# Completion ranks of the half rows of the output projection, used for semaphore waits

A Trainium2 kernel in raw Bass, reviewed for correctness before it was run.

## The reference

~~~python
import math
import jax, jax.numpy as jnp
from jax import lax
import numpy as np
D_MODEL = 1024
BATCH = 1
SEQ = 512
DEPTH = 1
Q_BLOCK = 128
EPS = 1e-6
MLA_HEADS = 8
MLA_Q_LORA = 384
MLA_KV_LORA = 256
MLA_NOPE = 128
MLA_ROPE = 64
MLA_V = 128
ROPE_BASE = 10000.0
DSA_HEADS = 8
DSA_HEAD_DIM = 128
IDX_HEADS = 8
IDX_DIM = 64
DSA_TOPK_MAX = 256
NSA_HEADS = 8
NSA_GROUPS = 2
NSA_HEAD_DIM = 128
CMP_STRIDE = 16
CMP_LEN = 2 * CMP_STRIDE
CMP_HIDDEN = 256
SEL_BLOCK = 64
SEL_COUNT = 16
WINDOW = 512
REL_BUCKETS = 32
REL_MAX_DIST = 128
REL_HEADS = DSA_HEADS + NSA_HEADS
MEM_LEN = 256
CROSS_HEADS = 4
CROSS_HEAD_DIM = D_MODEL // CROSS_HEADS
D_FF = 4 * D_MODEL
N_BRANCH = 3
BRANCH_WIDTH = D_MODEL
NORM_PRE_MIX, NORM_POST_MIX, NORM_PRE_CROSS, NORM_MEM, NORM_POST_CROSS, NORM_PRE_MLP, NORM_POST_MLP = 0, 1, 2, 3, 4, 5, 6
N_NORMS = 7
IN_WIDTHS = (
    MLA_Q_LORA, MLA_KV_LORA, MLA_ROPE,
    DSA_HEADS * DSA_HEAD_DIM, DSA_HEADS * DSA_HEAD_DIM, DSA_HEADS * DSA_HEAD_DIM,
    IDX_HEADS * IDX_DIM, IDX_DIM, IDX_HEADS,
    NSA_HEADS * NSA_HEAD_DIM,
    NSA_GROUPS * NSA_HEAD_DIM, NSA_GROUPS * NSA_HEAD_DIM,
    NSA_GROUPS * NSA_HEAD_DIM, NSA_GROUPS * NSA_HEAD_DIM,
    NSA_GROUPS * NSA_HEAD_DIM, NSA_GROUPS * NSA_HEAD_DIM,
    3 * NSA_HEADS,
    N_BRANCH * D_MODEL,
)
D_IN = sum(IN_WIDTHS)
kernel_name = 'hybrid_mla_dsa_nsa_gated_block'
def split_cols(p):
    offs = np.cumsum(IN_WIDTHS)[:-1].tolist()
    return jnp.split(p, offs, axis=-1)
def rmsnorm(x, g):
    xf = x.astype(jnp.float32)
    y = xf * lax.rsqrt(jnp.mean(xf * xf, axis=-1, keepdims=True) + EPS)
    return (y * g.astype(jnp.float32)).astype(x.dtype)
def masked_softmax(s, mask):
    s = jnp.where(mask, s.astype(jnp.float32), -jnp.inf)
    m = jnp.max(s, axis=-1, keepdims=True)
    m = jnp.where(jnp.isfinite(m), m, 0.0)
    p = jnp.exp(s - m)
    d = jnp.sum(p, axis=-1, keepdims=True)
    return p / jnp.where(d > 0, d, 1.0)
def rel_bucket(dist):
    n = jnp.maximum(dist, 0)
    exact = REL_BUCKETS // 2
    nf = jnp.maximum(n, 1).astype(jnp.float32)
    log_b = exact + (jnp.log(nf / exact) / math.log(REL_MAX_DIST / exact) * (REL_BUCKETS - exact)).astype(jnp.int32)
    return jnp.where(n < exact, n, jnp.minimum(log_b, REL_BUCKETS - 1))
def rope(x, cos, sin):
    x1, x2 = jnp.split(x.astype(jnp.float32), 2, axis=-1)
    return jnp.concatenate([x1 * cos - x2 * sin, x2 * cos + x1 * sin], axis=-1).astype(x.dtype)
def sweep_query_blocks(fn, seq):
    out = lax.map(fn, jnp.arange(seq // Q_BLOCK))
    return jax.tree_util.tree_map(
        lambda a: jnp.moveaxis(a, 0, 1).reshape((a.shape[1], seq) + a.shape[3:]), out)
def mla(q_lat, kv_lat, k_rope, positions, q_norm, kv_norm, w_uq, w_ukv):
    B, S, _ = q_lat.shape
    q = (rmsnorm(q_lat, q_norm) @ w_uq).reshape(B, S, MLA_HEADS, MLA_NOPE + MLA_ROPE)
    kv = (rmsnorm(kv_lat, kv_norm) @ w_ukv).reshape(B, S, MLA_HEADS, MLA_NOPE + MLA_V)
    q_nope, q_rope = q[..., :MLA_NOPE], q[..., MLA_NOPE:]
    k_nope, v = kv[..., :MLA_NOPE], kv[..., MLA_NOPE:]
    inv_freq = ROPE_BASE ** (-jnp.arange(0, MLA_ROPE, 2, dtype=jnp.float32) / MLA_ROPE)
    ang = positions.astype(jnp.float32)[..., None] * inv_freq
    cos, sin = jnp.cos(ang), jnp.sin(ang)
    q_rope = rope(q_rope, cos[:, :, None], sin[:, :, None])
    k_rope = rope(k_rope, cos, sin)
    scale = (MLA_NOPE + MLA_ROPE) ** -0.5
    kpos = jnp.arange(S)
    def block(i):
        t0 = i * Q_BLOCK
        qn = lax.dynamic_slice_in_dim(q_nope, t0, Q_BLOCK, axis=1)
        qr = lax.dynamic_slice_in_dim(q_rope, t0, Q_BLOCK, axis=1)
        s = jnp.einsum('bthd,bshd->bhts', qn, k_nope) + jnp.einsum('bthr,bsr->bhts', qr, k_rope)
        t = t0 + jnp.arange(Q_BLOCK)
        p = masked_softmax(s * scale, kpos[None, :] <= t[:, None]).astype(v.dtype)
        return jnp.einsum('bhts,bshd->bthd', p, v)
    return sweep_query_blocks(block, S).reshape(B, S, MLA_HEADS * MLA_V)
def dsa(q, k, v, iq, ik, iw, tab):
    B, S, _ = q.shape
    q = q.reshape(B, S, DSA_HEADS, DSA_HEAD_DIM)
    k = k.reshape(B, S, DSA_HEADS, DSA_HEAD_DIM)
    v = v.reshape(B, S, DSA_HEADS, DSA_HEAD_DIM)
    iq = iq.reshape(B, S, IDX_HEADS, IDX_DIM)
    topk = min(DSA_TOPK_MAX, S // 4)
    scale = DSA_HEAD_DIM ** -0.5
    kpos = jnp.arange(S)
    gather = jax.vmap(lambda arr, ids: arr[ids])
    def block(i):
        t0 = i * Q_BLOCK
        t = t0 + jnp.arange(Q_BLOCK)
        qb = lax.dynamic_slice_in_dim(q, t0, Q_BLOCK, axis=1)
        iqb = lax.dynamic_slice_in_dim(iq, t0, Q_BLOCK, axis=1)
        iwb = lax.dynamic_slice_in_dim(iw, t0, Q_BLOCK, axis=1)
        score = jnp.einsum('bth,bths->bts', iwb, jax.nn.relu(jnp.einsum('bthd,bsd->bths', iqb, ik)))
        score = jnp.where(kpos[None, :] <= t[:, None], score.astype(jnp.float32), -jnp.inf)
        _, idx = lax.top_k(score, topk)
        valid = idx <= t[None, :, None]
        kg = gather(k, idx)
        vg = gather(v, idx)
        bias = tab[rel_bucket(t[None, :, None] - idx)]
        s = jnp.einsum('bthd,btkhd->bhtk', qb, kg) * scale + jnp.transpose(bias, (0, 3, 1, 2))
        p = masked_softmax(s, valid[:, None]).astype(v.dtype)
        return jnp.einsum('bhtk,btkhd->bthd', p, vg)
    return sweep_query_blocks(block, S).reshape(B, S, DSA_HEADS * DSA_HEAD_DIM)
def nsa(q, kc, vc, ks, vs, kw, vw, gate, cmp_pos, cmp_w1, cmp_w2, tab):
    B, S, _ = q.shape
    G, HG, dk = NSA_GROUPS, NSA_HEADS // NSA_GROUPS, NSA_HEAD_DIM
    q = q.reshape(B, S, G, HG, dk)
    scale = dk ** -0.5
    t_all = jnp.arange(S)
    def compress(a, pos, w1, w2):
        a = a.reshape(B, S // CMP_STRIDE, CMP_STRIDE, G, dk)
        blocks = jnp.concatenate([a[:, :-1], a[:, 1:]], axis=2) + pos[None, None, :, None, :]
        nc_ = blocks.shape[1]
        flat = jnp.transpose(blocks, (0, 1, 3, 2, 4)).reshape(B, nc_, G, CMP_LEN * dk)
        return jax.nn.gelu(flat @ w1) @ w2
    k_cmp = compress(kc, cmp_pos[0], cmp_w1[0], cmp_w2[0])
    v_cmp = compress(vc, cmp_pos[1], cmp_w1[1], cmp_w2[1])
    nc = S // CMP_STRIDE - 1
    c_start = jnp.arange(nc) * CMP_STRIDE
    cmask = (c_start + CMP_LEN - 1)[None, :] <= t_all[:, None]
    p_c = masked_softmax(jnp.einsum('btghd,bcgd->bghtc', q, k_cmp) * scale, cmask)
    o_c = jnp.einsum('bghtc,bcgd->btghd', p_c.astype(v_cmp.dtype), v_cmp)
    ns = S // SEL_BLOCK
    j = jnp.arange(ns)
    j_start = j * SEL_BLOCK
    overlap = ((c_start[:, None] < j_start[None, :] + SEL_BLOCK) &
               (c_start[:, None] + CMP_LEN > j_start[None, :])).astype(jnp.float32)
    imp = jnp.einsum('bghtc,cj->bgtj', p_c, overlap)
    blk_t = t_all // SEL_BLOCK
    forced = (j[None, :] == 0) | (j[None, :] == blk_t[:, None]) | (j[None, :] == blk_t[:, None] - 1)
    imp = jnp.where(forced, jnp.inf, imp)
    imp = jnp.where(j_start[None, :] > t_all[:, None], -jnp.inf, imp)
    n_sel = min(SEL_COUNT, ns)
    _, sel_idx = lax.top_k(imp, n_sel)
    ks_blocks = jnp.transpose(ks.reshape(B, ns, SEL_BLOCK, G, dk), (0, 3, 1, 2, 4))
    vs_blocks = jnp.transpose(vs.reshape(B, ns, SEL_BLOCK, G, dk), (0, 3, 1, 2, 4))
    gather_blocks = jax.vmap(jax.vmap(lambda blk, ids: blk[ids]))
    pad = ((0, 0), (WINDOW, 0), (0, 0), (0, 0))
    kw_pad = jnp.pad(kw.reshape(B, S, G, dk), pad)
    vw_pad = jnp.pad(vw.reshape(B, S, G, dk), pad)
    tab_g = jnp.transpose(tab.reshape(REL_BUCKETS, G, HG), (1, 0, 2))
    g_idx = jnp.arange(G)[None, :, None, None]
    n_keys_sel = n_sel * SEL_BLOCK
    def block(i):
        t0 = i * Q_BLOCK
        tq = t0 + jnp.arange(Q_BLOCK)
        qb = lax.dynamic_slice_in_dim(q, t0, Q_BLOCK, axis=1)
        idx = lax.dynamic_slice_in_dim(sel_idx, t0, Q_BLOCK, axis=2)
        kg = gather_blocks(ks_blocks, idx).reshape(B, G, Q_BLOCK, n_keys_sel, dk)
        vg = gather_blocks(vs_blocks, idx).reshape(B, G, Q_BLOCK, n_keys_sel, dk)
        kpos = (idx[..., None] * SEL_BLOCK + jnp.arange(SEL_BLOCK)).reshape(B, G, Q_BLOCK, n_keys_sel)
        dist = tq[None, None, :, None] - kpos
        bias = tab_g[g_idx, rel_bucket(dist)]
        s = jnp.einsum('btghd,bgtkd->bghtk', qb, kg) * scale + jnp.transpose(bias, (0, 1, 4, 2, 3))
        p = masked_softmax(s, (dist >= 0)[:, :, None]).astype(vg.dtype)
        o_s = jnp.einsum('bghtk,bgtkd->btghd', p, vg)
        kwin = lax.dynamic_slice_in_dim(kw_pad, t0, WINDOW + Q_BLOCK, axis=1)
        vwin = lax.dynamic_slice_in_dim(vw_pad, t0, WINDOW + Q_BLOCK, axis=1)
        spos = t0 - WINDOW + jnp.arange(WINDOW + Q_BLOCK)
        wd = tq[:, None] - spos[None, :]
        wmask = (wd >= 0) & (wd < WINDOW) & (spos[None, :] >= 0)
        wbias = jnp.transpose(tab_g[:, rel_bucket(wd)], (0, 3, 1, 2))[None]
        s_w = jnp.einsum('btghd,bsgd->bghts', qb, kwin) * scale + wbias
        p_w = masked_softmax(s_w, wmask).astype(vwin.dtype)
        o_w = jnp.einsum('bghts,bsgd->btghd', p_w, vwin)
        return o_s, o_w
    o_s, o_w = sweep_query_blocks(block, S)
    gt = jax.nn.sigmoid(gate.reshape(B, S, 3, G, HG))[..., None]
    o = gt[:, :, 0] * o_c + gt[:, :, 1] * o_s + gt[:, :, 2] * o_w
    return o.reshape(B, S, NSA_HEADS * dk)
def cross_attn(h, m, wq, wkv, wo):
    B, S, _ = h.shape
    q = (h @ wq).reshape(B, S, CROSS_HEADS, CROSS_HEAD_DIM)
    kv = (m @ wkv).reshape(B, m.shape[1], 2, CROSS_HEADS, CROSS_HEAD_DIM)
    k, v = kv[:, :, 0], kv[:, :, 1]
    s = jnp.einsum('bthd,bmhd->bhtm', q, k) * CROSS_HEAD_DIM ** -0.5
    p = jax.nn.softmax(s.astype(jnp.float32), axis=-1).astype(v.dtype)
    return jnp.einsum('bhtm,bmhd->bthd', p, v).reshape(B, S, D_MODEL) @ wo
def setup_inputs(seed: int = 0) -> dict:
    key = jax.random.key(seed)
    ks = jax.random.split(key, 20)
    f32 = jnp.float32
    def nrm(k, shape):
        return jax.random.normal(k, shape, f32)
    def w(k, shape, fan_in):
        return nrm(k, shape) * fan_in ** -0.5
    dk = NSA_HEAD_DIM
    return {
        'x': nrm(ks[0], (BATCH, SEQ, D_MODEL)),
        'mem': nrm(ks[1], (BATCH, MEM_LEN, D_MODEL)),
        'positions': jnp.tile(jnp.arange(SEQ, dtype=jnp.int32)[None, :], (BATCH, 1)),
        'rel_bias': 0.5 * nrm(ks[2], (REL_BUCKETS, REL_HEADS)),
        'norm_gains': 1.0 + 0.05 * nrm(ks[3], (DEPTH, N_NORMS, D_MODEL)),
        'w_in': w(ks[4], (DEPTH, D_MODEL, D_IN), D_MODEL),
        'mla_q_norm': 1.0 + 0.05 * nrm(ks[5], (DEPTH, MLA_Q_LORA)),
        'mla_kv_norm': 1.0 + 0.05 * nrm(ks[6], (DEPTH, MLA_KV_LORA)),
        'mla_w_uq': w(ks[7], (DEPTH, MLA_Q_LORA, MLA_HEADS * (MLA_NOPE + MLA_ROPE)), MLA_Q_LORA),
        'mla_w_ukv': w(ks[8], (DEPTH, MLA_KV_LORA, MLA_HEADS * (MLA_NOPE + MLA_V)), MLA_KV_LORA),
        'nsa_cmp_pos': 0.5 * nrm(ks[9], (DEPTH, 2, CMP_LEN, dk)),
        'nsa_cmp_w1': w(ks[10], (DEPTH, 2, CMP_LEN * dk, CMP_HIDDEN), CMP_LEN * dk),
        'nsa_cmp_w2': w(ks[11], (DEPTH, 2, CMP_HIDDEN, dk), CMP_HIDDEN),
        'w_branch': w(ks[12], (DEPTH, N_BRANCH, BRANCH_WIDTH, D_MODEL), BRANCH_WIDTH),
        'w_out': w(ks[13], (DEPTH, D_MODEL, D_MODEL), D_MODEL),
        'cross_wq': w(ks[14], (DEPTH, D_MODEL, D_MODEL), D_MODEL),
        'cross_wkv': w(ks[15], (DEPTH, D_MODEL, 2 * D_MODEL), D_MODEL),
        'cross_wo': w(ks[16], (DEPTH, D_MODEL, D_MODEL), D_MODEL),
        'mlp_w1': w(ks[17], (DEPTH, D_MODEL, D_FF), D_MODEL),
        'mlp_w2': w(ks[18], (DEPTH, D_FF, D_MODEL), D_FF),
    }
def reference(x, mem, positions, rel_bias, norm_gains, w_in, mla_q_norm, mla_kv_norm,
              mla_w_uq, mla_w_ukv, nsa_cmp_pos, nsa_cmp_w1, nsa_cmp_w2, w_branch, w_out,
              cross_wq, cross_wkv, cross_wo, mlp_w1, mlp_w2):
    B, S, _ = x.shape
    tab_dsa = rel_bias[:, :DSA_HEADS]
    tab_nsa = rel_bias[:, DSA_HEADS:]
    for l in range(DEPTH):
        g = norm_gains[l]
        h = rmsnorm(x, g[NORM_PRE_MIX])
        (mla_q_lat, mla_kv_lat, mla_k_rope, dsa_q, dsa_k, dsa_v, idx_q, idx_k, idx_w,
         nsa_q, nsa_kc, nsa_vc, nsa_ks, nsa_vs, nsa_kw, nsa_vw, nsa_gate, branch_gate) = split_cols(h @ w_in[l])
        o_a = mla(mla_q_lat, mla_kv_lat, mla_k_rope, positions, mla_q_norm[l], mla_kv_norm[l],
                  mla_w_uq[l], mla_w_ukv[l])
        o_b = dsa(dsa_q, dsa_k, dsa_v, idx_q, idx_k, idx_w, tab_dsa)
        o_c = nsa(nsa_q, nsa_kc, nsa_vc, nsa_ks, nsa_vs, nsa_kw, nsa_vw, nsa_gate,
                  nsa_cmp_pos[l], nsa_cmp_w1[l], nsa_cmp_w2[l], tab_nsa)
        gates = jax.nn.sigmoid(branch_gate.reshape(B, S, N_BRANCH, D_MODEL))
        merged = (gates[:, :, 0] * (o_a @ w_branch[l, 0]) +
                  gates[:, :, 1] * (o_b @ w_branch[l, 1]) +
                  gates[:, :, 2] * (o_c @ w_branch[l, 2]))
        x = x + rmsnorm(merged @ w_out[l], g[NORM_POST_MIX])
        h = rmsnorm(x, g[NORM_PRE_CROSS])
        m = rmsnorm(mem, g[NORM_MEM])
        x = x + rmsnorm(cross_attn(h, m, cross_wq[l], cross_wkv[l], cross_wo[l]), g[NORM_POST_CROSS])
        h = rmsnorm(x, g[NORM_PRE_MLP])
        x = x + rmsnorm(jnp.square(jax.nn.relu(h @ mlp_w1[l])) @ mlp_w2[l], g[NORM_POST_MLP])
    return x
_drawn_inputs = setup_inputs
def setup_inputs(seed=0):
    import zlib
    import numpy as np
    out = dict(_drawn_inputs(seed))
    spreads = {}
    factors = {'mla_q_norm': 3.792, 'mla_kv_norm': 2.708}
    for name, (base, spread) in spreads.items():
        noise = np.random.default_rng([zlib.crc32(name.encode()), seed]).standard_normal(out[name].shape)
        drawn = base * np.exp(spread * noise) if base else spread * noise
        out[name] = __import__('jax').numpy.asarray(drawn.astype(out[name].dtype))
    for name, factor in factors.items():
        out[name] = (out[name] * factor).astype(out[name].dtype)
    return out
~~~

## The kernel before

This version deadlocked:

~~~text
DeadlockException: Deadlock detected!
simulate(): machine quiescent with 11 timeline(s) still parked — deadlock:
  core 0 I-11732: parked on SemWait { wait: SyncWait { sync_type: semaphore, id: 175, ant_name: Some("row_squares0"), wait_mode: sem_ge_imm, wait_value: Some(9), wait_reg: None }, receive_overhead_ns: 7 }
  core 0 I-11734: parked on DeviceAcquire { device: Engine { engine: DVE, component: WAIT_STAGE }, role: OTHER, parts: DeviceParts { mask: 65535, mode: 0 } }
  core 0 I-11736: parked on DeviceAcquire { device: Engine { engine: DVE, component: WAIT_STAGE }, role: OTHER, parts: DeviceParts { mask: 65535, mode: 0 } }
  core 0 I-11738: parked on DeviceAcquire { device: Engine { engine: DVE, component: WAIT_STAGE }, role: OTHER, parts: DeviceParts { mask: 65535, mode: 0 } }
  core 0 I-11740: parked on DeviceAcquire { device: Engine { engine: DVE, component: WAIT_STAGE }, role: OTHER, parts: DeviceParts { mask: 65535, mode: 0 } }
  core 0 I-12527: parked on SemWait { wait: SyncWait { sync_type: semaphore, id: 196, ant_name: Some("hidden_low_again0"), wait_mode: sem_ge_imm, wait_value: Some(4), wait_reg: None }, receive_overhead_ns: 8 }
  core 0 I-347: parked on SemWait { wait: SyncWait { sync_type: semaphore, id: 117, ant_name: Some("slab_low_ready"), wait_mode: sem_ge_imm, wait_value: Some(124), wait_reg: None }, receive_overhead_ns: 0 }
[cut]
~~~

Parts that the change does not touch are left out, as marked.

~~~python
from contextlib import ExitStack
import numpy as np
import concourse.bass as bass
import concourse.mybir as mybir
F32 = mybir.dt.float32
F32R = mybir.dt.float32r
I32 = mybir.dt.int32
ALU = mybir.AluOpType
ACT = mybir.ActivationFunctionType
AX = mybir.AxisListType.X
P = 128
T = 512
NT = T // P
D = 1024
KD = D // P
EPS = 1e-6
NEG = -1e30
FILL = -3e38
TOPK = 128
DQ, DKV, ROPE = 384, 256, 64
MLA_SCALE = (128 + ROPE) ** -0.5
HEAD_SCALE = 128 ** -0.5
CROSS_SCALE = 256 ** -0.5
MEM = 256
NC = T // 16 - 1
FF = 4 * D
SW = 256
GROUPS = D // SW
WIDTHS = (DQ, DKV, ROPE, D, D, D, 512, 64, 8, D, 256, 256, 256, 256, 256, 256, 24, 3 * D)
COLS = [sum(WIDTHS[:i]) for i in range(len(WIDTHS))]
(C_LAT, _, _, C_DQ, C_DK, C_DV, C_IQ, C_IK, _, C_NQ, C_KC, C_VC, C_KS, C_VS, C_KW, C_VW, C_NG,
 C_BG) = COLS
TRI = [P * sum(range(1, i + 1)) for i in range(NT)]
UNIT = P * NT * (NT + 1) // 2
# ... lines 35 to 54 left out
def layer(nc, a, out):
    ctx = ExitStack()
    KB = 1024
# ... lines 58 to 60 left out
    def sem(name):
        return ctx.enter_context(nc.semaphore(name))
    with ctx:
# ... lines 64 to 104 left out
        FLAT = 32 * 2 * NC
# ... lines 106 to 120 left out
        XN = at("residual_rows", [P, NT, D], 186)
# ... lines 122 to 147 left out
        XA = at("residual_rows_again", [P, NT, D], 48)
# ... lines 149 to 176 left out
        def ps(name, shape):
            return ctx.enter_context(nc.psum_tensor(name, shape, F32))
        G = [ps("dense0", [P, 2, T]), ps("dense1", [P, 2, T])]
        SS = ps("score", [P, 2, T])
        S = [SS[:, 0, :], SS[:, 1, :]]
        W = ps("turned", [P, 2, T])
        PT, OT = W[:, 0, :], W[:, 1, :]
        SCORE = [S[0], S[1], PT]
        TURNED = [PT, S[0]]
        TURNS_AHEAD = 3
        ATT = [S[1], OT]
        CROSS = [S[0], PT, OT, S[1]]
        FORM = [SS, W, G]
# ... lines 190 to 247 left out
                slab(("kc",), square_slab(win, C_KC, C_KC + SW))
                slab(("vc",), square_slab(win, C_VC, C_VC + SW))
        merge_slabs(1, compress_slabs)
        NSA_BEGIN = [("nq", 0), ("cw", (1, 2)), ("kk", 0), ("cw", (1, 3)), ("vv", 0)]
        for name, i in NSA_BEGIN:
            nsa_slab(name, i)
        for name, i in (("nq", 1), ("nq", 2), ("kk", 1), ("vv", 1), ("nq", 3)):
            nsa_slab(name, i)
        merge_slabs(2)
        def row_slab(name, w, n, kk, k0=0):
            slab(name, [(w[:, k0 + 4 * kk:k0 + 4 * kk + 4, n * T:(n + 1) * T], lambda t: wide(t, 4, T))])
        w_out = rows("w_out")
        woSums = nc.dram_tensor("wo_weight_sums", (4, P, 4, T), F32, kind="Internal").ap()
        def wo_quarter(k, n):
            return w_out[:, k:KD:2, n * T:(n + 1) * T]
        for i, src in enumerate((wo_quarter(0, 0), wo_quarter(1, 0), woSums[0], woSums[1], wo_quarter(1, 1), woSums[2], woSums[3])):
            slab(("wo", i), [(src, lambda t: wide(t, 4, T))])
        for n in range(GROUPS):
            slab(("ck", n), square_slab(rows("cross_wkv"), n * SW, (n + 1) * SW))
        for n in range(2):
            for kk in range(2):
                row_slab(("cv", n, kk), rows("cross_wkv")[:, :, D:2 * D], n, kk)
        for n in range(GROUPS):
            slab(("cq", n), square_slab(rows("cross_wq"), n * SW, (n + 1) * SW))
        for kk in range(2):
            for n in range(2):
                row_slab(("co", n, kk), rows("cross_wo"), n, kk)
        FIRST_UP = len(slabs)
        SEGMENTS, FORMS = 4, 7
        for g in range(SEGMENTS):
            for u in range(4 * g, 4 * g + 4):
                slab(("up", u), square_slab(rows("mlp_w1"), u * SW, (u + 1) * SW))
            if g < SEGMENTS - 1:
                for i in range(FORMS):
                    slab(("form", g, i), [])
        for n in range(2):
            for kk in range(2):
                row_slab(("down", n, kk), rows("mlp_w2"), n, kk, 8 * (SEGMENTS - 1))
        SLABS = len(slabs)
        landed, counts = [], [0, 0]
        for s, pieces in enumerate(slabs[:FIRST_UP]):
            counts[s % 2] += 16 * len(pieces)
            landed.append(counts[s % 2])
        upRaw = [raw[FIRST_UP % 2], raw[1 - FIRST_UP % 2]]
        w2 = rows("mlp_w2")
        def quarter(g, k, n):
            return w2[:, 8 * g + k:8 * g + 8:2, n * T:(n + 1) * T]
        raw_place = {s: raw[s % 2] for s in range(FIRST_UP)}
        for g in range(SEGMENTS):
            for u in range(4 * g, 4 * g + 4):
                raw_place[slab_at["up", u]] = upRaw[u % 2]
        for g in range(SEGMENTS - 1):
            for i, place in enumerate((spareRaw[0], upRaw[0], spareRaw[0], spareRaw[2], upRaw[1], spareRaw[1], upRaw[1])):
                raw_place[slab_at["form", g, i]] = place
        for i, place in enumerate((*spareRaw, upRaw[0])):
            raw_place[slab_at["down", i // 2, i % 2]] = place
        halved = {slab_at[name] for name in slab_at if name[0] in ("cw", "ck", "cv")}
        halved |= {slab_at[name, 1, n] for name in ("bg", "bp") for n in range(1, GROUPS)}
        halved |= {slab_at[name] for name in (("lat", 0), ("nq", 0), ("kk", 0), ("vv", 0), ("cq", 0), *(("wo", i) for i in range(7)),
                                              ("up", 0), ("up", 1), ("up", 4), ("up", 8), ("up", 12))}
        halved |= {slab_at["form", g, i] for g in range(SEGMENTS - 1) for i in range(FORMS)}
        pieces_of = {s: 2 if s in halved else 1 for s in range(SLABS)}
        pieces_of.update({slab_at[name]: 4 for name in (("bp", 1, 1), ("bg", 1, 2), ("bp", 1, 2), ("bg", 1, 3),
                                                        ("bp", 1, 3), ("nq", 0), ("kk", 0), ("vv", 0))})
        pieces_of[slab_at["wo", 2]] = 4
        pieces_of.update({slab_at["form", g, 2]: 4 for g in range(SEGMENTS - 1)})
        split_at = [sum(pieces_of[i] for i in range(s + 1)) for s in range(SLABS)]
        def half_pieces(s, dst, src):
            step = KD // pieces_of[s]
            return [(dst[:, k:k + step, :], src[:, k:k + step, :]) for k in range(0, KD, step)]
        def split_pieces(s, dst, src):
            if s == slab_at["lat", 2]:
                return [(dst[:, :, 0:P + 32], src[:, :, 0:P + 32])]
            if s == slab_at["krik",]:
                return [(dst[:, :, 0:P], src[:, :, 0:P])]
            if slab_at["uq", 0] <= s < slab_at["uq", 0] + 8 and (s - slab_at["uq", 0]) % 2 == 0:
                d = wide(dst, 3, 384)[:, :, 0:256].rearrange("p k (h c) -> p k h c", h=2)
                e = wide(dst, 3, 384)[:, :, 256:384].rearrange("p k (x h c) -> p k x h c", x=2, h=2)
                r = wide(src, 3, 384).rearrange("p k (h c) -> p k h c", c=192)
                return [(d, r[:, :, :, 0:128]), (e[:, :, 0], r[:, :, :, 128:160]), (e[:, :, 1], r[:, :, :, 160:192])]
            if slab_at["ukv", 0] <= s < slab_at["ukv", 0] + 8 and (s - slab_at["ukv", 0]) % 2 == 0:
                return [(wide(dst, 2, 512), wide(src, 2, 512))]
            return [(dst[:, :, :], src[:, :, :])]
        product_at, takers, ready_at, used_at = {}, [], {}, {}
        events = [0]
        def part(s):
            events[0] += 1
            used_at[s] = events[0]
        def product(name, taker, s=None):
            product_at[name] = len(takers)
            takers.append(taker)
            part(s)
            ready_at[name] = events[0]
        XB = [W, SS, W, SS]
        for i in range(NT - 1):
            part(None)
            ready_at["x", i] = events[0]
        part(None)
        ready_at["x", NT - 1] = events[0]
        product(("lat", 0), "A", slab_at["lat", 0])
        part(None)
        ready_at["setup"] = events[0]
        for i in range(1, 3):
            product(("lat", i), "A", slab_at["lat", i])
        product("krik", "V", slab_at["krik",])
        product(("iq", 0), "A", slab_at["iq", 0])
        product(("iq", 1), "V", slab_at["iq", 1])
        for i in range(3):
            product(("latT", i), "V")
        for p in range(4):
            product(("m1", p), "A", slab_at["uq", p])
            product(("m2", p), "V", slab_at["uq", p])
            product(("m3", p), "A", slab_at["ukv", p])
            product(("m4", p), "A", slab_at["ukv", p])
        def compress_part(i):
            part(slab_at["cw", *i])
            ready_at["hid", i[0]] = events[0]
        def compress_products(name, n):
            if n:
                compress_part(compress_step(name, n))
            elif name == "bp":
                product("kc", "A", slab_at["kc",])
                product("vc", "A", slab_at["vc",])
        def merge_products(b, after=lambda name, n: None):
            for n in range(GROUPS):
                product(("bg", b, n), "A", slab_at["bg", b, n])
                after("bg", n)
                product(("bp", b, n), "V", slab_at["bp", b, n])
                after("bp", n)
        merge_products(0)
        for p in range(4):
            product(("dq", p), "A", slab_at["dq", p])
            product(("dk", p), "V", slab_at["dk", p])
            product(("dv", p), "A", slab_at["dv", p])
        merge_products(1, compress_products)
        for name, i in NSA_BEGIN:
            if name == "cw":
                compress_part(i)
                continue
            if name == "vv":
                product("hidT", "A")
            product((name, i), {"nq": "A", "kk": "V", "vv": "A"}[name], slab_at[name, i])
        product("cmp", "V")
        for name, i in (("nq", 1), ("nq", 2), ("kk", 1), ("vv", 1), ("nq", 3)):
            product((name, i), {"nq": "A", "kk": "V", "vv": "A"}[name], slab_at[name, i])
        merge_products(2)
        for i in range(FORMS):
            product(("wo", i), "A" if i in (0, 2) else "V", slab_at["wo", i])
        for n in range(GROUPS):
            product(("ck", n), "V", slab_at["ck", n])
        for n in range(2):
            part(slab_at["cv", n, 0])
            product(("cv", n), "A", slab_at["cv", n, 1])
        for n in range(GROUPS):
            product(("cq", n), "A", slab_at["cq", n])
        for pair in range(2):
            for kk, n in ((0, 0), (0, 1), (1, 0), (1, 1)) if pair == 0 else ((0, 0), (1, 0), (0, 1), (1, 1)):
                if kk == 0:
                    part(slab_at["co", n, 0])
                else:
                    for t in (2 * pair, 2 * pair + 1):
                        product(("co", n, t), "V", slab_at["co", n, 1])
        for g in range(SEGMENTS):
            for u in range(4 * g, 4 * g + 4):
                product(("up", u), "A", slab_at["up", u])
            if g < SEGMENTS - 1:
                for i in range(FORMS):
                    part(slab_at["form", g, i])
                    ready_at["form", g, i] = events[0]
        part(slab_at["down", 0, 0])
        for t in range(NT):
            product(("down", 0, t), "V", slab_at["down", 0, 1])
        for t in range(NT):
            if t == NT - 1:
                part(slab_at["down", 1, 0])
            product(("down", 1, t), "V", slab_at["down", 1, 1])
        held = {slab_at["co", 0, 0]: 0, slab_at["co", 1, 1]: 1}
        def split_high(s):
            return heldH[held[s]] if s in held else wh[s % 2]
        def split_low(s):
            return heldL[held[s]] if s in held else wl[s % 2]
        place_free = {s: used_at[s - 2] for s in range(2, SLABS)}
        place_free[slab_at["co", 0, 0]] = ready_at["cv", 1]
        place_free[slab_at["co", 0, 1]] = used_at[slab_at["cq", 2]]
        place_free[slab_at["co", 1, 1]] = ready_at["cq", 3]
        place_free[slab_at["up", 1]] = used_at[slab_at["co", 1, 0]]
        def row_bank(name, n, t):
            g = product_at[(*name, 0, 0)]
            return G[(g + (n if name == ("co",) else t // 2)) % 2][:, t % 2, :]
        def form_pair(g, i):
            return (G[product_at["up", 4 * g + 2] % 2] if i % 3 == 2 else FORM[i % 3])[:, :, :]
        def corner(n, t):
            return sums[((1, 3), (6, 5))[t // 2][n]][:, t % 2, :]
        def wo_pair(i):
            g = product_at["wo", 0]
            return (G[g % 2], W, G[1 - g % 2])[(0, 1, 2, 0, 1, 2, 1)[i]][:, :, :]
        def wo_corner(n, t):
            return yN[:, t, n * T:(n + 1) * T]
        def row_rank(name, n, t):
            if name == ("wo",):
                return t + (2 * n if t < 2 else 6 - 2 * n)
            return 4 * (t // 2) + 2 * n + t % 2 if name == ("co",) else NT * n + t
        taken_count = [takers[:i + 1].count(t) for i, t in enumerate(takers)]
        UNITS_MLA, UNITS_DSA = 8, 16
        NSA_TILES = 4 * NT + 2
        def tile_order(unit):
            return range(NT - 1, -1, -1) if unit % 2 else range(NT)
        TILE_NSA = UNITS_DSA * NT
        INDEX_TILES = 3 * 8
        INDEX = [S[0], S[1], PT, OT]
        INDEX_FIRST = 6
        s_setup = sem("setup_loaded")
        s_ident = sem("ident_loaded")
        s_gain = sem("gain_row_loaded")
        eps_ready = sem("eps_ready")
        gain_spread = sem("gain_row_spread")
        rope_zeroed = sem("rope_keys_zeroed")
        rope_split = sem("rope_split")
        s_x = [sem(f"x_loaded{t}") for t in range(NT)]
        s_first = sem("first_half_slab_loaded")
        s_pos = sem("positions_loaded")
        s_strip0 = sem("causal_strip_loaded")
        loaded = [sem("slab_loaded0"), sem("slab_loaded1")]
        high_ready = sem("slab_high_ready")
        low_ready = sem("slab_low_ready")
        product_ready = sem("product_ready")
        taken = {"A": sem("product_taken_by_act"), "V": sem("product_taken_by_dve")}
        act_step = sem("act_step")
        dve_step = sem("dve_step")
        x_scaled = sem("x_rows_scaled")
        xsum_ready = sem("x_square_sums")
        xroot_ready = sem("x_root_arg")
        root_done = sem("root_done")
        hidden_high = sem("hidden_high_ready")
        hidden_split = sem("hidden_split")
        setup_taken = sem("setup_taken")
        bias_row_ready = sem("bias_row_ready")
        scratch_written = sem("scratch_written")
        angle_ready = sem("angle_ready")
        sine_ready = sem("sine_ready")
        latsum_ready = sem("latent_square_sums")
        lat_scaled = sem("latent_scaled")
        lat_high = sem("latent_high_ready")
        index_ready = sem("index_scores_ready")
        index_taken = sem("index_scores_taken")
        index_added = sem("index_scores_added")
        selection_ready = sem("selection_ready")
        score_ready = sem("scores_ready")
        score_taken = sem("scores_taken")
        exp_done = sem("exp_done")
        probs_ready = sem("probs_ready")
        turned_ready = sem("turned_ready")
        probsT_ready = sem("probsT_ready")
        attended_ready = sem("attended_ready")
        attended_high = sem("attended_high")
        attended_taken = sem("attended_taken")
        merge_added = sem("merge_added")
        strips_loaded = [sem("strips_loaded0"), sem("strips_loaded1")]
        biased_ready = sem("biased_ready")
        hid_taken = sem("hidden_rows_taken")
        gates_ready = sem("nsa_gates_ready")
        flat_ready = sem("flat_ready")
        flat_high = sem("flat_high_ready")
        flat_split = sem("flat_split")
        cmp2_loaded = sem("cmp_w2_loaded")
        cmpmax_ready = sem("cmp_max_ready")
        cmpexp_done = sem("cmp_exp_done")
        merged_high = sem("merged_high_ready")
        merged_ready = sem("merged_ready")
        x2_loaded = sem("x_loaded_again")
        mem_loaded = sem("mem_loaded")
        memsum_ready = sem("mem_square_sums")
        memroot_ready = sem("mem_root_arg")
        mem_scaled = sem("mem_scaled")
        mem_turned = sem("mem_turned")
        mem_taken = sem("mem_taken")
        mem_high = sem("mem_high_ready")
        gains_loaded = sem("gain_rows_loaded")
        gains2_loaded = sem("gain_rows_loaded_again")
        gains3_loaded = sem("last_gain_rows_loaded")
        row_squared = [sem(f"row_squares{j}") for j in range(3)]
        row_summed = [sem(f"row_sums{j}") for j in range(3)]
        row_rooted = [sem(f"row_roots{j}") for j in range(3)]
        resid_ready = [sem(f"residual_rows{j}") for j in range(2)]
        pre_squared = [sem(f"pre_squares{j}") for j in range(2)]
        pre_rooted = [sem(f"pre_roots{j}") for j in range(2)]
        hrow_ready = [sem(f"hidden_rows{j}") for j in range(2)]
        hturned = [sem(f"hidden_turned{j}") for j in range(2)]
        hhigh = [sem(f"hidden_high_again{j}") for j in range(2)]
        hlow = [sem(f"hidden_low_again{j}") for j in range(2)]
        first_scaled = sem("first_halves_scaled")
        last_scaled = sem("last_halves_scaled")
        row_inverse = sem("row_inverse")
        out_ready = sem("out_rows_ready")
        cross_ready = sem("cross_scores_ready")
        cross_taken = sem("cross_scores_taken")
        cmax_ready = sem("cross_max_ready")
        cprobs_ready = sem("cross_probs_ready")
        cturned_ready = sem("cross_turned_ready")
        cprobsT_ready = sem("cross_probsT_ready")
        catt_ready = sem("cross_attended_ready")
        catt_high = sem("cross_attended_high")
        catt_taken = sem("cross_attended_taken")
        up_relu = sem("up_relu")
        up_squared = sem("up_squared")
        up_high = sem("up_high_ready")
        up_ready = sem("up_ready")
        wo_summed = sem("wo_weight_sums_written")
        wo_scaled = sem("wo_rows_scaled")
        merged_summed = sem("merged_sums_ready")
        merged_sums_high = sem("merged_sums_high_ready")
        merged_sums_low = sem("merged_sums_low_ready")
        up_summed = sem("up_sums_ready")
        up_loaded = [sem("up_slab_loaded0"), sem("up_slab_loaded1")]
        quarter_loaded = [sem(f"down_quarter_loaded{i}") for i in range(3)]
        quarter_added = [sem(f"down_quarter_added{i}") for i in range(3)]
        form_copied = sem("form_products_copied")
        form_taken = sem("form_products_taken")
        sums_joined = sem("down_sums_joined")
        spilled = sem("residual_rows_spilled")
        x3_loaded = sem("residual_rows_loaded")
        out_written = sem("out_written")
        source_ready = {s: (loaded[s % 2], landed[s]) for s in range(FIRST_UP)}
        for g in range(SEGMENTS):
            for u in range(4 * g, 4 * g + 4):
                source_ready[slab_at["up", u]] = (up_loaded[u % 2], 16 * (3 * g + u % 4 // 2 + 1))
        for g in range(SEGMENTS - 1):
            for i, ready_for in enumerate(((quarter_loaded[0], 16 * (g + 1)), (up_loaded[0], 16 * (3 * g + 3)),
                                           (quarter_added[0], 16 * (g + 1)), (quarter_loaded[2], 16 * (g + 1)),
                                           (quarter_added[2], 16 * (3 * g + 2)), (quarter_added[1], 16 * (g + 1)),
                                           (quarter_added[2], 16 * (3 * g + 3)))):
                source_ready[slab_at["form", g, i]] = ready_for
        for i in range(4):
            source_ready[slab_at["down", i // 2, i % 2]] = (quarter_loaded[i], 16 * SEGMENTS) if i < 3 else (up_loaded[0], 16 * 3 * SEGMENTS)
        kept = nc.dram_tensor("residual_scratch", (P, NT, D), F32, kind="Internal").ap()
        scratch = nc.dram_tensor("bias_scratch", (16, T + P), F32, kind="Internal").ap()
        block = ctx.enter_context(nc.Block())
        def out_row(w):
            return w[0].rearrange("(t p) d -> p t d", p=P)
        @block.sync
        def _(sp):
            def load_rows(t):
                sp.dma_start(xN[:, t, :], out_row(a["x"])[:, t, :]).then_inc(s_x[t], 16)
            def load(s):
                if s >= 2:
                    sp.wait_ge(low_ready, split_at[s - 2])
                for src, view in slabs[s]:
                    sp.dma_start(view(raw[s % 2]), src).then_inc(loaded[s % 2], 16)
            first, second = half_pieces(0, raw[0], slabs[0][0][0])
            load_rows(0)
            sp.dma_start(*first).then_inc(s_first, 16)
            load_rows(1)
            sp.dma_start(*second).then_inc(loaded[0], 16)
            for t in range(2, NT):
                load_rows(t)
            sp.dma_start(gainRows[0:56, :], a["norm_gains"][0].rearrange("n (k p) -> (n k) p", p=P)).then_inc(s_setup, 16)
            sp.dma_start(gainRows[56:59, :], a["mla_q_norm"][0].rearrange("(k p) -> k p", p=P)).then_inc(s_setup, 16)
            sp.dma_start(gainRows[59:61, :], a["mla_kv_norm"][0].rearrange("(k p) -> k p", p=P)).then_inc(s_setup, 16)
            sp.dma_start(posRows[:, :], a["nsa_cmp_pos"][0].rearrange("n l d -> (n l) d")).then_inc(s_setup, 16)
            sp.dma_start(tab[:, :], a["rel_bias"]).then_inc(s_setup, 16)
            sp.dma_start(onehot[:, :], a["c_onehot"]).then_inc(s_setup, 16)
            load(1)
            sp.dma_start(turn, a["c_turn"]).then_inc(s_pos, 16)
            sp.dma_start(posI[:, :], a["positions"][0].partition_broadcast(P)).then_inc(s_pos, 16)
            sp.dma_start(strip0[:, :], a["c_strip"]).then_inc(s_strip0, 16)
            for s in range(2, slab_at["cw", 0, 0]):
                load(s)
            sp.wait_ge(attended_taken, 16)
            sp.dma_start(cmpW2[:, :, :, :].rearrange("p n k d -> p (n k) d"),
                         a["nsa_cmp_w2"][0].rearrange("n (k p) d -> p (n k) d", p=P)).then_inc(cmp2_loaded, 16)
            sp.dma_start(late[:, :, :], a["c_late"]).then_inc(cmp2_loaded, 16)
            for s in range(slab_at["cw", 0, 0], FIRST_UP):
                if s == slab_at["wo", 2]:
                    sp.wait_ge(wo_summed, 176)
                load(s)
            def split_done(name):
                sp.wait_ge(low_ready, split_at[slab_at[name]])
            def load_up(u):
                sp.dma_start(upRaw[u % 2][:, :, :], slabs[slab_at["up", u]][0][0]).then_inc(up_loaded[u % 2], 16)
            def load_quarter(place, g, k, n, signal):
                sp.dma_start(wide(place, 4, T), quarter(g, k, n)).then_inc(signal, 16)
            def load_down(i, signal):
                sp.dma_start(wide(raw_place[slab_at["down", i // 2, i % 2]], 4, T),
                             slabs[slab_at["down", i // 2, i % 2]][0][0]).then_inc(signal, 16)
            for g in range(SEGMENTS):
                last = g == SEGMENTS - 1
                if g:
                    split_done(("form", g - 1, 1))
                    load_up(4 * g)
                    for i, j in ((2, 0), (3, 2), (5, 1)):
                        split_done(("form", g - 1, i))
                        if last:
                            load_down(j, quarter_loaded[j])
                        else:
                            load_quarter(spareRaw[j], g, *((0, 0), (0, 1), (1, 1))[j], quarter_loaded[j])
                    split_done(("form", g - 1, 6))
                    load_up(4 * g + 1)
                    split_done(("up", 4 * g))
                    load_up(4 * g + 2)
                else:
                    sp.wait_ge(low_ready, split_at[FIRST_UP - 2])
# ... lines 649 to 678 left out
        def _(pe):
# ... lines 680 to 1216 left out
            FORM_ACT = (0, 1, 3, 6, 4, 5, 2)
# ... lines 1218 to 1731 left out
        def _(dve):
            steps = [0]
            V = nc.vector
# ... lines 1735 to 1802 left out
            MAGIC = 1.5 * 2.0 ** 23
            C1 = 6.28125
            C2 = 2 * np.pi - C1
            PI = 3.1415925
# ... lines 1807 to 2338 left out
        def _(pool):
            Q = nc.gpsimd
# ... lines 2341 to 2424 left out
INS = ("x", "mem", "positions", "rel_bias", "norm_gains", "w_in", "mla_q_norm", "mla_kv_norm", "mla_w_uq",
       "mla_w_ukv", "nsa_cmp_pos", "nsa_cmp_w1", "nsa_cmp_w2", "w_branch", "w_out", "cross_wq", "cross_wkv",
       "cross_wo", "mlp_w1", "mlp_w2")
def kernel(**inputs):
# ... lines 2429 to 2433 left out
    aps = {name: nc.dram_tensor(f"in_{name}", v.shape, mybir.dt.from_np(v.dtype), kind="ExternalInput").ap()
           for name, v in given.items()}
    out = nc.dram_tensor("out", (1, T, D), F32, kind="ExternalOutput").ap()
# ... lines 2437 to 2440 left out
~~~

## The change

The output projection `w_out` is computed from seven block products, so its four output corners finish in an order of their own. `row_rank` gives each half row (n, t) its position in that order, and semaphore waits on the half rows are derived from the rank. The change renumbers the lower half (t of 2 and 3), so that the eight half rows take ranks 0 to 7: upper left, upper right, lower right, lower left.

~~~diff
--- before.py
+++ after.py
@@ -444,9 +444,9 @@
         def wo_corner(n, t):
             return yN[:, t, n * T:(n + 1) * T]
         def row_rank(name, n, t):
             if name == ("wo",):
-                return t + (2 * n if t < 2 else 6 - 2 * n)
+                return t + (2 * n if t < 2 else 4 - 2 * n)
             return 4 * (t // 2) + 2 * n + t % 2 if name == ("co",) else NT * n + t
         taken_count = [takers[:i + 1].count(t) for i, t in enumerate(takers)]
         UNITS_MLA, UNITS_DSA = 8, 16
         NSA_TILES = 4 * NT + 2
~~~

## The check

The check is the build for the chip, then a run in the instruction-level simulator with its race detector on. The run must end, and the outputs must be finite and agree with the reference within bounds. The ways it can end:

A. it passes
B. a data race: two accesses to the same memory (SBUF, PSUM or DRAM) that nothing orders, a PSUM bank conflict among them
C. a semaphore race: a wait that different increments can meet, or an increment or clear that is not ordered with a wait and can change what the wait sees
D. deadlock or hang: instructions wait on each other for ever, whether the build finds the cycle, the simulator stops, or the run times out
E. NaN or inf turns up in an output or on the way
F. wrong values: finite, but they differ from the reference by more than the check allows
G. a read of memory that was never written or still holds another tile's data, or an access out of bounds
H. the build refuses the kernel: no space, an operand or instruction that the hardware rules do not allow, or a check of the builder such as low-precision accumulation
I. the chip stops the program with an error

## The review, before the run

**Ranks, with numbers.** Before, `t + (2 * n if t < 2 else 6 - 2 * n)` gave these ranks:
- (n=0, t=0,1): 0, 1
- (n=1, t=0,1): 2, 3
- (n=1, t=2,3): 6, 7
- (n=0, t=2,3): 8, 9

Ranks 4 and 5 are missing and the top is 9, though only 2 * NT = 8 half rows exist. A wait of rank + 1 for (0, 2) is 9. That is the parked value on `row_squares0`, which eight increments cannot reach. With `4 - 2 * n` the lower half becomes (1,2)=4, (1,3)=5, (0,2)=6, (0,3)=7. This is a permutation of 0..7, and the largest wait is 8.

**Is the order the true one?** A permutation that disagreed with the emission order would let a wait pass too early, which is a race or a wrong sum. The slabs are `wo_quarter(0, 0), wo_quarter(1, 0), woSums[0], woSums[1], wo_quarter(1, 1), woSums[2], woSums[3]`.
- Products 0 and 1 are A11·B11 and A12·B21, so the upper left corner closes after 1.
- If the sums come in the usual seven-product order, the upper right corner closes after product 4 (B22), the lower right after 5 and the lower left after 6.
- The MLP's `corner` agrees: `((1, 3), (6, 5))[t // 2][n]` puts the lower right at form 5 and the lower left at form 6.

So n=1 comes before n=0 in the lower half, as the new ranks say. For t ≥ 2 the last half is n=0. The old wait of 9 shows that the consumer does wait on n=0 there, so the new waits should be 7 and 8.

**The other parked waits.** The DVE instructions at WAIT_STAGE queue behind the first.
- The wait on `hidden_low_again0` for 4 fits hidden rows that lack the statistics of t=2 and 3.
- SP's `slab_low_ready` 124 is a slab boundary. The visible `pieces_of` total 118 through `wo`, and each `ck` slab adds 2, so 124 is the end of ck 2. SP is loading two slabs later and is held up by the same stall.
- None of the visible entries needs a second cause, though the list is cut.

**PSUM.** `wo_pair` cycles G, W, G', G, W, G', W. The takers are A for products 0 and 2 and V for the rest, in product order. The next user is ck 0, at product g+7, on `G[1 - g % 2]`, which product 5 used last. A wait on the taker two products back covers it. ck 1 takes `G[g % 2]`, last used by product 3, which V takes before product 6. The Trainium skill's PSUM page requires engines to be kept apart per bank and quadrant. The change moves no bank, and the earlier run raised no race in this part before it stopped.

**SBUF and DRAM.** `wo_corner` gives each (n, t) its own 512 columns of `yN`; the rank does not enter the address. SP waits `wo_summed` for 176, or eleven DMAs at 16, before it loads the first sum slab. The earlier run got past that.

**Other names.** The `("co",)` ranks are 0..7 by pairs, and the default `NT * n + t` is also 0..7. Both are unchanged.

**Numerics, shapes and build.** Only Python integers in wait values change, so operands, dtypes and memory are the same. The earlier version built. The values of the seven-product projection were never compared, because the run stopped first. A wrong sign in a sum or a join would appear only now.

**Least trust.** The left-out ACT loops that increment `row_squared[0]` and the DVE consumer of rows 2 and 3 deserve the least trust. The waits on the lower left drop from 9 and 10 to 7 and 8, and those of 5 and 6 on the lower right are sound only if ACT squares the lower right corner before the lower left. Everything after the old stop, from cross attention to the MLP, also runs for the first time behind this projection.

Chances: A 0.66, B 0.09, C 0.03, D 0.07, E 0.02, F 0.10, G 0.02, H 0.01, I 0.00.

Forecast: A

## The result

The version passed the check. It also gave the right result on a Trainium2 chip.

## Why

**What the two runs decide.** Only the constant in `row_rank` differs between the versions. The earlier version stopped with `row_squares0` parked at wait value 9. The later one ends, is free of reported races, and agrees with the reference in the simulator and on the chip. So the constant caused that deadlock, and no second fault showed behind it.

**Why 9 could not be met.** There are two column halves and `NT = 4` row blocks, so eight half rows.
- The old lower-half formula, `6 - 2 * n`, gave 6 and 7 for n=1 and 8 and 9 for n=0. Ranks 4 and 5 were never used.
- Read as rank plus one, the parked 9 is half row (0, 2), and (0, 3) would have asked for 10.
- With one increment per half row the semaphore stops at 8.

The lines that wait on and increment `row_squared[0]` are left out. The rank-plus-one form and the single increment are therefore read from the value 9, and the code order of waiter and incrementer cannot be placed.

**Why the new numbers fit.** `t + (2 * n if t < 2 else 4 - 2 * n)` gives 0, 1 (upper left), 2, 3 (upper right), 4, 5 (lower right) and 6, 7 (lower left). Each rank occurs once and the top is 7.

The order also has to be the one in which the corners finish. The slab order ends `wo_quarter(1, 1), woSums[2], woSums[3]`. In Winograd's form of the seven-product scheme, which the three plain quarters fit, and if `woSums` hold its sums in the matching order, these close the upper right, the lower right and the lower left in turn. The MLP's table, `((1, 3), (6, 5))[t // 2][n]`, gives the index in `sums` that holds each corner; in the same corner order the indices rise: 1, 3, 5, 6. They name buffers, so this is weaker evidence of the order in which corners finish. The `wo` loop itself is left out, so this is a fit with the visible code. The clean race detector supports it.

**The other parked waits.** `slab_low_ready` at 124 is reached by adding `pieces_of` up to slab `("ck", 2)`: 118 through `wo`, then 2 per `ck` slab. That total takes eight `cw` slabs, whose list is partly left out. If the parked instruction is a load on SP, which the report does not say but its low id I-347 fits, then `sp.wait_ge(low_ready, split_at[s - 2])` in `load` belongs to `("cv", 0, 0)`, two slabs on. This is a later stage held back. The listing is cut, so the full chain of waits is not shown; the passing run shows that it clears once the rank is right.

**Small slips that would break it (not run).**
- `5 - 2 * n` gives (0, 3) rank 8, which again asks for 9 of 8.
- `2 - 2 * n` gives (1, 2) rank 2, equal to (1, 0). A wait on (1, 2) would pass after (1, 0), and one on (0, 2), then rank 4, after (1, 2), each before its own half row was squared: a race or stale statistics.
- The `("co",)` formula, `4 * (t // 2) + 2 * n + t % 2`, puts the lower left at 4 and 5. A wait on that half alone would then be met by the lower right corner.

**Buffers.** The rank enters no address. `wo_corner` gives each half row its own part of `yN`, and `wo_pair` fixes the PSUM banks by product. Both are unchanged and now have a clean run over the whole kernel.

**Not settled.** A clean run does not show that every wait is the smallest safe one, nor whether some waits on this semaphore are covered by other ordering.

## On a chip

The version also gave the right result on a Trainium2 chip, so the main question is answered by a run. By the Trainium skill's "PSUM — Partial Sum Buffer", two engines in one bank and quadrant at once raise an error and can return wrong data, and the chip run shows only that the timings it met were clean.

## The review in hindsight

The forecast was right. The deciding step was to write out all eight ranks for both formulas: "Ranks 4 and 5 are missing and the top is 9, though only 2 * NT = 8 half rows exist", and to match the result to the parked value 9.

The second useful step was to ask whether a valid permutation is also the true order: "A permutation that disagreed with the emission order would let a wait pass too early". It answered this from the slab list and from `corner`, and marked the left-out loops as the place of least trust.

The count of 118 through `wo` and 124 at the third `ck` slab agrees with the visible `pieces_of`, given eight `cw` slabs. It was a sound way to place a second parked wait behind the projection, though placing it does not by itself rule out a second cause.

One step was read too firmly: `corner` indexes the `sums` buffers, and the review took its numbers 5 and 6 as the order of the forms. The slab list gave the same order, and the outcome agrees with it.

## What to carry to other kernels

When a wait value is computed from a formula for an item's place in an order, list the formula's value for every item. Where each item raises the semaphore once, by 1, from zero, the list must be a permutation of 0 to count minus one, and the largest wait must not exceed the number of increments. A count names an item only where the increments come in a fixed order, so check that too. Then check the order against the order in which the work is issued: a wait above the greatest total hangs, a rank that is too large but reachable waits for later items than it needs and can close a cycle, and too small a rank can let a consumer start early. When a deadlock report names a wait value, compare it first with the greatest total its producer can reach.
